# A change to a kernel

A Trainium2 kernel in Tile. Each change is traced through the code before it is run; then its result is given, and at the end why.

## The reference

~~~python
import math
import jax, jax.numpy as jnp
from jax import lax
import numpy as np
D_MODEL = 1024
BATCH = 1
SEQ = 1024
DEPTH = 1
DEC_BATCH = 1
DEC_SEQ = 1024
PAST_LEN = 128
D_MIX = D_MODEL
MLA_HEADS = 4
NOPE_DIM = 128
ROPE_DIM = 64
V_DIM = 128
QK_DIM = NOPE_DIM + ROPE_DIM
Q_LORA = 256
KV_LORA = 128
ROPE_THETA = 10000.0
Q_BLOCK = 128
MLA_WIDTH = MLA_HEADS * V_DIM
FOURIER_WIDTH = D_MIX - MLA_WIDTH
F_GROUPS = 8
F_GROUP_DIM = FOURIER_WIDTH // F_GROUPS
D_IN = Q_LORA + KV_LORA + ROPE_DIM + FOURIER_WIDTH
D_FF = int(math.ceil(8 * D_MODEL / 3 / 256) * 256)
N_MOD = 6
EPS = 1e-6
kernel_name = "hybrid_mla_fnet_adaln_encoder"
def rmsnorm(x, g):
    xf = x.astype(jnp.float32)
    y = xf * lax.rsqrt(jnp.mean(xf * xf, axis=-1, keepdims=True) + EPS)
    return (y * g.astype(jnp.float32)).astype(x.dtype)
def rope_tables(seq):
    pos = jnp.arange(seq, dtype=jnp.float32)
    inv = 1.0 / (ROPE_THETA ** (jnp.arange(0, ROPE_DIM, 2, dtype=jnp.float32) / ROPE_DIM))
    ang = pos[:, None] * inv[None, :]
    return jnp.cos(ang), jnp.sin(ang)
def apply_rope(x, cos, sin):
    half = ROPE_DIM // 2
    xf = x.astype(jnp.float32)
    x1, x2 = xf[..., :half], xf[..., half:]
    out = jnp.concatenate([x1 * cos - x2 * sin, x2 * cos + x1 * sin], axis=-1)
    return out.astype(x.dtype)
def mla_group(q_lat, kv_lat, k_pe, g_q_lat, w_uq, g_kv_lat, w_ukv):
    b, s, _ = q_lat.shape
    cos, sin = rope_tables(s)
    q = (rmsnorm(q_lat, g_q_lat) @ w_uq).reshape(b, s, MLA_HEADS, QK_DIM)
    q_nope, q_pe = q[..., :NOPE_DIM], q[..., NOPE_DIM:]
    q_pe = apply_rope(q_pe, cos[:, None, :], sin[:, None, :])
    kv = (rmsnorm(kv_lat, g_kv_lat) @ w_ukv).reshape(b, s, MLA_HEADS, NOPE_DIM + V_DIM)
    k_nope, v = kv[..., :NOPE_DIM], kv[..., NOPE_DIM:]
    k_pe = apply_rope(k_pe, cos, sin)
    scale = 1.0 / math.sqrt(QK_DIM)
    nb = s // Q_BLOCK
    qn = q_nope.reshape(b, nb, Q_BLOCK, MLA_HEADS, NOPE_DIM).transpose(1, 0, 2, 3, 4)
    qp = q_pe.reshape(b, nb, Q_BLOCK, MLA_HEADS, ROPE_DIM).transpose(1, 0, 2, 3, 4)
    def attend(args):
        qn_b, qp_b = args
        sc = (jnp.einsum('bqhd,bkhd->bhqk', qn_b, k_nope)
              + jnp.einsum('bqhr,bkr->bhqk', qp_b, k_pe)).astype(jnp.float32) * scale
        p = jax.nn.softmax(sc, axis=-1).astype(v.dtype)
        return jnp.einsum('bhqk,bkhd->bqhd', p, v)
    o = lax.map(attend, (qn, qp))
    return o.transpose(1, 0, 2, 3, 4).reshape(b, s, MLA_WIDTH)
def fourier_group(f_in, w_four):
    b, s, _ = f_in.shape
    f = f_in.reshape(b, s, F_GROUPS, F_GROUP_DIM).astype(jnp.float32)
    fr = jnp.real(jnp.fft.fft2(f, axes=(1, 3), norm='ortho')).astype(f_in.dtype)
    out = jnp.einsum('bsgc,gcd->bsgd', fr, w_four)
    return out.reshape(b, s, FOURIER_WIDTH)
def layer(x, c, w_ada, b_ada, g_mix, w_in, g_q_lat, w_uq, g_kv_lat, w_ukv, w_four,
          w_out, g_ffn, w_gate, w_up, w_down):
    mod = jax.nn.silu(c) @ w_ada + b_ada
    sh1, sc1, ga1, sh2, sc2, ga2 = [m[:, None, :] for m in jnp.split(mod, N_MOD, axis=-1)]
    h = rmsnorm(x, g_mix) * (1.0 + sc1) + sh1
    z = h @ w_in
    o1 = Q_LORA
    o2 = o1 + KV_LORA
    o3 = o2 + ROPE_DIM
    q_lat, kv_lat, k_pe, f_in = z[..., :o1], z[..., o1:o2], z[..., o2:o3], z[..., o3:]
    y_mla = mla_group(q_lat, kv_lat, k_pe, g_q_lat, w_uq, g_kv_lat, w_ukv)
    y_four = fourier_group(f_in, w_four)
    mix = jnp.concatenate([y_mla, y_four], axis=-1) @ w_out
    x = x + ga1 * mix
    h2 = rmsnorm(x, g_ffn) * (1.0 + sc2) + sh2
    ffn = (jax.nn.silu(h2 @ w_gate) * (h2 @ w_up)) @ w_down
    return x + ga2 * ffn
def setup_inputs(seed: int = 0) -> dict:
    key = jax.random.key(seed)
    ks = jax.random.split(key, 24)
    f32 = jnp.float32
    def nrm(k, shape, fan_in, mult=1.0):
        return jax.random.normal(k, shape, f32) * (mult * fan_in ** -0.5)
    def gain(k, shape):
        return 1.0 + 0.05 * jax.random.normal(k, shape, f32)
    return {
        "x_prompt": jax.random.normal(ks[0], (BATCH, SEQ, D_MODEL), f32),
        "x_sample": jax.random.normal(ks[1], (DEC_BATCH, DEC_SEQ, D_MODEL), f32),
        "c_prompt": jax.random.normal(ks[2], (BATCH, D_MODEL), f32),
        "c_sample": jax.random.normal(ks[3], (DEC_BATCH, D_MODEL), f32),
        "w_ada": nrm(ks[4], (DEPTH, D_MODEL, N_MOD * D_MODEL), D_MODEL, 0.5),
        "b_ada": 0.02 * jax.random.normal(ks[5], (DEPTH, N_MOD * D_MODEL), f32),
        "g_mix": gain(ks[6], (DEPTH, D_MODEL)),
        "w_in": nrm(ks[7], (DEPTH, D_MODEL, D_IN), D_MODEL),
        "g_q_lat": gain(ks[8], (DEPTH, Q_LORA)),
        "w_uq": nrm(ks[9], (DEPTH, Q_LORA, MLA_HEADS * QK_DIM), Q_LORA),
        "g_kv_lat": gain(ks[10], (DEPTH, KV_LORA)),
        "w_ukv": nrm(ks[11], (DEPTH, KV_LORA, MLA_HEADS * (NOPE_DIM + V_DIM)), KV_LORA),
        "w_four": nrm(ks[12], (DEPTH, F_GROUPS, F_GROUP_DIM, F_GROUP_DIM), F_GROUP_DIM),
        "w_out": nrm(ks[13], (DEPTH, D_MIX, D_MODEL), D_MIX),
        "g_ffn": gain(ks[14], (DEPTH, D_MODEL)),
        "w_gate": nrm(ks[15], (DEPTH, D_MODEL, D_FF), D_MODEL),
        "w_up": nrm(ks[16], (DEPTH, D_MODEL, D_FF), D_MODEL),
        "w_down": nrm(ks[17], (DEPTH, D_FF, D_MODEL), D_FF),
        "g_final": gain(ks[18], (D_MODEL,)),
    }
def reference(x_prompt, x_sample, c_prompt, c_sample, w_ada, b_ada, g_mix, w_in, g_q_lat,
              w_uq, g_kv_lat, w_ukv, w_four, w_out, g_ffn, w_gate, w_up, w_down, g_final):
    def trunk(x, c):
        for l in range(DEPTH):
            x = layer(x, c, w_ada[l], b_ada[l], g_mix[l], w_in[l], g_q_lat[l], w_uq[l],
                      g_kv_lat[l], w_ukv[l], w_four[l], w_out[l], g_ffn[l], w_gate[l],
                      w_up[l], w_down[l])
        return rmsnorm(x, g_final)
    y_prompt = trunk(x_prompt, c_prompt)
    y_sample = trunk(x_sample, c_sample)
    return (y_prompt, y_sample)
_drawn_inputs = setup_inputs
def setup_inputs(seed=0):
    import zlib
    import numpy as np
    out = dict(_drawn_inputs(seed))
    spreads = {}
    factors = {'b_ada': 2.799,
     'g_mix': 6.41,
     'g_q_lat': 8.0,
     'w_uq': 3.144,
     'g_kv_lat': 8.0,
     'g_ffn': 3.898}
    for name, (base, spread) in spreads.items():
        noise = np.random.default_rng([zlib.crc32(name.encode()), seed]).standard_normal(out[name].shape)
        drawn = base * np.exp(spread * noise) if base else spread * noise
        out[name] = __import__('jax').numpy.asarray(drawn.astype(out[name].dtype))
    for name, factor in factors.items():
        out[name] = (out[name] * factor).astype(out[name].dtype)
    return out
~~~

## The kernel

This version passes the check below. Parts that the changes do not touch are left out, as marked.

~~~python
import functools
import math
from contextlib import ExitStack
import numpy as np
import concourse.bass as bass
import concourse.tile as tile
from concourse import mybir
from concourse.masks import make_identity
from concourse._compat import with_exitstack
F32 = mybir.dt.float32
F32R = mybir.dt.float32r
BF16 = mybir.dt.bfloat16
# ... lines 13 to 17 left out
P = 128
D = 1024
N = 1024
NC = D // P
HEADS = 4
# ... lines 23 to 26 left out
KVL = 128
# ... lines 28 to 44 left out
NT = 514
NX = 2 * (NCOS + NNYQ)
@with_exitstack
def hybrid_encoder_kernel(ctx: ExitStack, tc: tile.TileContext, a: dict):
    nc = tc.nc
    here = {}
    def rd(t):
        return t.bitcast(F32)
    def split(hi, lo, src):
        here["a"] = nc.scalar.copy(hi, src).ins
        here["v"] = nc.vector.tensor_tensor(out=lo, in0=src, in1=rd(hi), op=ALU.subtract).ins
# ... lines 56 to 58 left out
    def behind():
        st = ExitStack()
        st.enter_context(tc.issue_after(here["a"]))
        st.enter_context(tc.issue_after(here["v"]))
        return st
# ... lines 64 to 67 left out
    const = ctx.enter_context(tc.tile_pool(name="const", bufs=1))
    tiny = ctx.enter_context(tc.tile_pool(name="tiny", bufs=4))
    dram = ctx.enter_context(tc.tile_pool(name="dram", bufs=1, space=DRAM))
    ident = const.tile([P, P], F32, name="ident")
    make_identity(nc, ident)
    identr = const.tile([P, P], F32R, name="identr")
    nc.vector.tensor_copy(identr, ident)
# ... lines 75 to 96 left out
    ga_d = dram.tile([P, 512], F32, name="ga_d")
# ... lines 98 to 103 left out
    lat_d = [[dram.tile([P, 4, N], F32, name=f"lat_d{s}{i}") for i in range(2)] for s in range(2)]
    ckv_d = [[dram.tile([P, 8, KVL], F32, name=f"ckv_d{s}{i}") for i in range(2)] for s in range(2)]
# ... lines 106 to 118 left out
    def mod_vecs(mr, bank, bT, gT, bcol, gi, sv, shv):
        pt = bank().rearrange("p (a b) -> p a b", a=4)
        for c in range(4):
            nc.tensor.transpose(pt[:, c, :], mr[:, c * P : (c + 1) * P], ident)
# ... lines 123 to 128 left out
    zpool = ExitStack()
# ... lines 130 to 135 left out
    with ExitStack() as st:
        p1b = st.enter_context(ExitStack())
        w2 = p1b.enter_context(tc.tile_pool(name="p1b", bufs=1, side="right", reuse_waits="tile"))
        w = st.enter_context(tc.tile_pool(name="p1", bufs=1, reuse_waits="tile"))
        pp = st.enter_context(tc.tile_pool(name="p1_ps", bufs=8, space=PSUM, reuse_waits="tile"))
        def bank():
            return pp.tile([P, 512], F32, tag="b", name="bank")
        def xtile():
            return w2.tile([P, D], F32, tag="x", name="xt", bufs=4)
        def stile(name):
            return w.tile([P, 512], F32, tag="sk", name=name, bufs=3)
        wuqT = w.tile([P, HEADS, QL], F32, tag="hh0", name="wuqT")
        wq = w2.tile([P, 4, 512], F32, tag="wada", name="wq", bufs=2).rearrange("p a b -> p (a b)")[:, :1536].rearrange("p (a b) -> p a b", a=2)
# ... lines 149 to 155 left out
        lw = w.tile([P, 4, P], F32, name="lw")
        zoc = [w.tile([P, NC, ZOW], F32R, name=f"zoc{i}") for i in range(2)]
        pk = w.tile([P, 2, KVL], F32, tag="kv", name="pk", bufs=2).rearrange("p a b -> p (a b)")[:, :211]
# ... lines 159 to 166 left out
        def wada_tile():
            return w2.tile([P, 4, 512], F32, tag="wada", name="wada", bufs=2)
# ... lines 169 to 175 left out
        def mod_mm(key, c, wt):
            if c == 0:
                mods[key] = bank()
            for n, j in enumerate((2, 3, 0, 1)):
                with tc.issue_after(here["m"]) if n else ExitStack():
                    here["m"] = nc.tensor.matmul(
                        mods[key][32 * j : 32 * j + 32, :], scT[:, c, :], wt[:, j, :], start=(c == 0), stop=(c == NC - 1)).ins
        def mod_row(key):
            mr = stile("modrow")
            nc.vector.tensor_copy(mr, mods.pop(key))
            return mr
# ... lines 187 to 193 left out
        def fold_q(wukT):
            for h in range(HEADS):
                ps = bank().rearrange("p (a b) -> p a b", a=4)
                for c in range(2):
                    nc.tensor.matmul(ps[:, c, :], wuqT[:, h, c * P : (c + 1) * P], wukT[:, h, :], start=True, stop=True)
                    nc.vector.scalar_tensor_tensor(
                        out=wq[:, c, h * P : (h + 1) * P], in0=ps[:, c, :], scalar=gq[:, c : c + 1], in1=gkvr,
# ... lines 201 to 205 left out
        def fold_out(h, wo2, wuvT, outs):
            for g in range(2):
                gs = slice(512 * g, 512 * g + 512)
                ps = bank()
                nc.tensor.matmul(ps, wuvT[:, h, :], wo2[:, h % 2, gs], start=True, stop=True)
                nc.vector.tensor_scalar(out=outs[g], in0=ps, scalar1=gq[:, 2:3], scalar2=None, op0=ALU.mult)
                folded.append((wo_d[:, h, gs], outs[g]))
# ... lines 213 to 216 left out
        def small_weights():
            w4 = w.tile([P, 4, 2, GD], F32, tag="gah0", name="w4")
            nc.sync.dma_start(w4, a["w4"])
            for b in range(2):
                pr = slice(64 * b, 64 * b + 64)
                for k, op in enumerate((ALU.add, ALU.subtract)):
                    nc.vector.tensor_tensor(out=lw[pr, :, 64 * k + 32 * b : 64 * k + 32 * b + 32], in0=w4[pr, :, 0, 0:32],
                                            in1=w4[pr, :, 1, 0:32], op=op)
                nc.vector.tensor_copy(lw[pr, :, 64 + 32 * b], w4[pr, :, 0, 32])
        def extras():
# ... lines 227 to 232 left out
            wo4 = []
            for c in range(NC):
                if c + 1 < NC:
                    nxt = mod_load(c + 1, cols1, wada_tile())
                else:
                    wo4.append(wo_load(2, wada_tile().rearrange("p a b -> p (a b)").rearrange("p (a b) -> p a b", a=2)))
                    bga = stile("bga")
                    nc.sync.dma_start(bga, a["bga"])
                mod_mm(1, c, wt)
                wt = nxt
# ... lines 243 to 251 stand in the diff
                gs = slice(512 * g, 512 * g + 512)
                ga = [w.tile([P, 512], F32, tag=f"gah{s}", name="gah") for s in range(2)]
                for s in range(2):
                    nc.sync.dma_start(ga[s], ga_d[32 * g + s, :].partition_broadcast(P))
                yield
                for c in range(4):
# ... lines 258 to 265 stand in the diff
                        nc.sync.dma_start(wm_d[s][:, c, gs], so)
                        if k == 1:
                            nc.sync.dma_start(
                                wn_d[NNYQ * s : NNYQ * s + NNYQ, gs].rearrange("(k r) n -> r k n", k=3)[4 * i : 4 * i + 4],
                                so[0:97:32, :].unsqueeze(1).broadcast_to([4, 3, 512]))
                    if c % 2 == 1:
                        yield
            yield
        def wz_load(i, t):
            t = t[:, : 4 * DZ].rearrange("p (a b) -> p a b", a=4)
# ... lines 276 to 280 left out
        def prep_wcs(i, wf):
            ps = bank().rearrange("p (a b) -> p a b", a=4)
            for p in range(4):
                nc.tensor.matmul(ps[:, p, :], wf[:, p, (i % 2) * P : (i % 2 + 1) * P], c2, start=True, stop=True)
            for v, sl in ((ps[:, :, 0:64], slice(0, NCOS)), (ps[:, :, 64:128], slice(NZC, NCS))):
# ... lines 286 to 288 left out
                nc.vector.tensor_tensor(out=l, in0=v, in1=rd(h), op=ALU.subtract)
            v = ps[:, :, 64:128:32].unsqueeze(1).broadcast_to([P, 3, 4, 2])
# ... lines 291 to 293 left out
            nc.vector.tensor_tensor(out=l, in0=v, in1=rd(h), op=ALU.subtract)
        pairs = [(s, j) for s in range(2) for j in range(4)]
        st1 = {}
        def x_load(k):
            s, j = pairs[k]
            st1["x", k] = [xtile() for _ in range(2)]
            for u in range(2):
                nc.sync.dma_start(st1["x", k][u], xs[s][rows(j, u), :])
        def xt_load(k):
            s, j = pairs[k]
            st1["hf", k] = w.tile([P, NC, 2, P], F32, tag=("hh0", "hl0")[k % 2], name="xT")
            nc.sync.dma_start(st1["hf", k], a[f"xt{s}"][j].rearrange("p (c u t) -> p c u t", c=NC, u=2))
        def norm(k):
            if ("x", k) not in st1:
                x_load(k)
            ms = tiny.tile([P, 2], F32, name="ms")
            xt = st1["x", k]
            for u in range(2):
                t = xt[u]
                jk = w.tile([P, D], BF16, tag="junk", name="junk", bufs=1)
                nc.scalar.activation(jk, t, AF.Square, scale=1.0 / 32.0, accum_out=ms[:, u : u + 1])
            r = rstd(ms, 2)
            if k > 1:
                st1["r", k] = r
                return
            for u in range(2):
                nc.vector.tensor_scalar(out=xt[u], in0=xt[u], scalar1=r[:, u : u + 1], scalar2=None, op0=ALU.mult)
        def scale_t(k):
            s, j = pairs[k]
            hf = st1["hf", k]
            r = st1.pop(("r", k))
            rr = bank()[:, : 2 * P]
            for u in range(2):
                nc.tensor.transpose(rr[:, u * P : u * P + P], r[:, u : u + 1].broadcast_to([P, P]), ident)
            for g in range(4):
                h = hf[:, 2 * g : 2 * g + 2].rearrange("p c u t -> p c (u t)")
# ... lines 330 to 333 left out
        def flip(k, g):
            s, j = pairs[k]
            if g == 0:
                st1["hf", k] = w2.tile([P, NC, 2, P], F32, tag="hf", name="hf", bufs=1)
                if k == 0:
                    st1["hh", k] = w.tile([P, NC, 2, P], F32R, tag="hh0", name="hh")
                    st1["hl", k] = w.tile([P, NC, 2, P], F32R, tag="hl0", name="hl")
            hf, xt = st1["hf", k], st1["x", k]
            pt = bank().rearrange("p (c u t) -> p c u t", c=2, u=2)
            for c in range(2):
                for u in range(2):
                    cc = 2 * g + c
                    nc.tensor.transpose(pt[:, c, u, :], xt[u][:, cc * P : (cc + 1) * P], ident)
            for c in range(2):
                cc = 2 * g + c
                if k == 0 and cc == 1:
                    nc.vector.tensor_scalar(out=hf[:, cc], in0=pt[:, c], scalar1=s1[s][:, cc : cc + 1],
                                            scalar2=sh1[s][:, cc : cc + 1], op0=ALU.mult, op1=ALU.add)
                    continue
                nc.scalar.activation(hf[:, cc], pt[:, c], AF.Identity, bias=sh1[s][:, cc : cc + 1], scale=s1[s][:, cc : cc + 1])
            if k == 0:
                gs = slice(2 * g, 2 * g + 2)
                split(st1["hh", k][:, gs], st1["hl", k][:, gs], hf[:, gs])
        def evenodd(k, root=None):
            hf = st1.pop(("hf", k))
            eo = []
            if k % 2 == 1:
                both = [w.tile([P, 2, NC, P], F32R, tag=f"h{t}1", name=f"eo{t}") for t in "hl"]
            for i, op in enumerate((ALU.add, ALU.subtract)):
                f = w.tile([P, NC, P], F32, tag="eo", name="eo", bufs=1)
                if k % 2 == 1:
                    fh, fl = both[0][:, i], both[1][:, i]
                else:
                    fh = w.tile([P, NC, P], F32R, tag=f"eoh{i}", name="eoh", bufs=1)
                    fl = w.tile([P, NC, P], F32R, tag=f"eol{i}", name="eol", bufs=1)
                for g in range(2):
                    gs = slice(4 * g, 4 * g + 4)
                    with tc.issue_after(root) if root is not None and i == 1 else ExitStack():
                        nc.gpsimd.tensor_tensor(out=f[:, gs], in0=hf[:, gs, 0, :], in1=hf[:, gs, 1, :], op=op)
                    split(fh[:, gs], fl[:, gs], f[:, gs])
                eo.append((fh, fl))
            st1["eo", k] = eo
        def zproj(k, u):
            hh, hl_ = st1["hh", k], st1["hl", k]
            pz = bank()
            for c in range(NC):
                mm3(pz[:, :DZ], hh[:, c, u, :], hl_[:, c, u, :], wz_h[:, c, :], wz_l[:, c, :], c == 0, c == NC - 1)
            z_out(k, u, pz, stile("lat"))
        def zboth(k, between):
            eo = st1["eo", k]
            pz = [bank() for _ in range(2)]
            for i in range(2):
                for c in range(NC):
                    mm3(pz[i][:, :DZ], eo[i][0][:, c, :], eo[i][1][:, c, :], wz_h[:, c, :], wz_l[:, c, :], c == 0, c == NC - 1)
                if i == 0:
                    between()
# ... lines 390 to 397 stand in the diff
                                               op0=ALU.mult, op1=ALU.add)
            for u in range(2):
                z_out(k, u, sk[u], sk[u])
        def z_out(k, u, pz, sk):
            s, j = pairs[k]
            ti = 4 * u + j
            jk = w.tile([P, D], BF16, tag="junk", name="junk", bufs=1)
            mz = tiny.tile([P, 2], F32, name="mz")
            nc.scalar.activation(jk[:, :QL], pz[:, :QL], AF.Square, scale=1.0 / 16.0, accum_out=mz[:, 0:1])
            here["sq"] = nc.scalar.activation(jk[:, QL : QL + KVL], pz[:, QL : QL + KVL], AF.Square,
                                              scale=1.0 / math.sqrt(KVL), accum_out=mz[:, 1:2]).ins
            rz = rstd(mz, 2)
            kp = pz[:, QL + KVL : DZ]
            t1 = w.tile([P, 2 * ROPE], F32, tag="t1", name="t1", bufs=2)
            nc.vector.tensor_tensor(out=t1[:, :64], in0=kp, in1=ropec[:, ti, :], op=ALU.mult)
            nc.vector.tensor_tensor(out=t1[:, 64:96], in0=kp[:, 32:], in1=ropes[:, ti, :32], op=ALU.mult)
            nc.vector.tensor_tensor(out=t1[:, 96:], in0=kp[:, :32], in1=ropes[:, ti, 32:], op=ALU.mult)
            for d in range(2):
                nc.gpsimd.tensor_tensor(out=sk[:, 384 + 64 * d : 448 + 64 * d], in0=t1[:, :64], in1=t1[:, 64:], op=ALU.add)
            nc.vector.tensor_scalar(out=sk[:, :QL], in0=pz[:, :QL], scalar1=rz[:, 0:1], scalar2=None, op0=ALU.mult)
            nc.vector.tensor_scalar(out=sk[:, QL : QL + KVL], in0=pz[:, QL : QL + KVL], scalar1=rz[:, 1:2],
                                    scalar2=None, op0=ALU.mult)
# ... lines 420 to 439 stand in the diff
            n0, n1 = ((0, NZC), (NZC, NCS))[i]
            pc = bank()
            for c in range(NC):
                mm3(pc[:, : n1 - n0], eo[i][0][:, c, :], eo[i][1][:, c, :], wcs_h[:, c, n0:n1], wcs_l[:, c, n0:n1],
                    c == 0, c == NC - 1)
            z = (zc, zs)[i][s]
            if j % 2 == 0:
                nc.scalar.copy(z[:, j, :], pc[:, : n1 - n0])
            else:
# ... lines 449 to 459 left out
            if i == 1 and j == 0:
                for k in range(2):
                    nc.vector.tensor_copy(zoc[k][:, :, 2 * s : 2 * s + 2], rd(eo[1][k][:, :, 0:2]))
# ... lines 463 to 469 left out
        def wide(tag, shape=(P, 4, 512)):
            return (w2 if tag == "hf" else w).tile(list(shape), F32, tag=tag, name="wide")
# ... lines 472 to 475 left out
        nc.gpsimd.memset(lw, 0.0)
        wuvT = w.tile([P, HEADS, KVL], F32, tag="gah1", name="wuvT")
        nc.sync.dma_start(wuvT, a["wuvT"])
        wo2 = [wo_load(0, wide("hf", (P, 2, D)))]
# ... lines 480 to 486 left out
        def wf_load(q):
            wf.append(w.tile([P, 4, 256], F32, tag=("eoh0", "eol0", "eoh1", "eol1")[q], name="wf", bufs=1))
# ... lines 489 to 494 left out
        wo2.append(wo_load(1, wide("hl1", (P, 2, D))))
        wt.append(mod_load(3, cols0, wada_tile()))
# ... lines 497 to 507 left out
        norm(0)
        wz0 = wz_load(0, wide("hf", (P, 4 * 512)))
# ... lines 510 to 513 left out
        with tc.issue_after(here["m"]):
# ... lines 515 to 523 left out
        for dst, so in folded[4:]:
            nc.sync.dma_start(dst, so)
        nc.sync.dma_start(wq_d, wq)
        for dst, so in folded[:4]:
            nc.sync.dma_start(dst, so)
# ... lines 529 to 533 left out
        mr = w.tile([P, 4, 256], F32, tag="eol1", name="modrow", bufs=1).rearrange("p a b -> p (a b)")[:, :512]
        nc.vector.tensor_copy(mr, mods.pop(0))
        mod_vecs(mr, bank, bT, gT, 0, 0, s1, sh1)
# ... lines 537 to 540 left out
        flip(0, 2)
        flip(0, 3)
        x_load(2)
        with behind():
            norm(1)
        norm1 = here["p"]
        more = extras()
        next(more)
        zproj(0, 0)
        evenodd(0, norm1)
# ... lines 551 to 559 stand in the diff
                flip(1, 1)
            next(more, None)
            latents(0, 0)
            flip(1, 2)
            flip(1, 3)
            next(more, None)
            latents(0, 1)
            next(more, None)
# ... lines 568 to 574 stand in the diff
                if k + 1 < nk:
                    here["l0"] = here["a"], here["v"]
                latents(k, 1)
        def pair(k):
            if k == 0:
                return first_pair()
            if k + 2 < nk:
                xt_load(k + 2)
            if k + 3 < nk:
                x_load(k + 3)
            def prepare():
                scale_t(k + 1)
                if 2 < k + 2 < nk:
                    norm(k + 2)
# ... lines 589 to 607 stand in the diff
        p1b.close()
        P2 = ExitStack()
        wr = P2.enter_context(tc.tile_pool(name="praw", bufs=1, side="right", reuse_waits="tile"))
        tb = [[None] * 2, [None] * 2]
        def raw_tile(name):
            return wr.tile([P, NT], F32, tag="raw", name=name, bufs=8)
        raws = {}
        for k, n in enumerate((NT, 512)):
            for c in range(2):
                raws[k, c] = raw_tile("raw")
                nc.sync.dma_start(raws[k, c][:, :n], a["tcos" if k == 0 else "tsin"][:, c, :])
        tb[0] = [wr.tile([P, 2, NT], F32R, name=f"tb0{i}") for i in range(2)]
        tcor = wr.tile([P, NTE], F32R, name="tcor")
# ... lines 621 to 623 left out
        zxs = [wr.tile([P, NX], F32R, name=f"zx{i}") for i in range(2)]
        split(zxs[0], zxs[1], zx)
        def zcos_split(s):
            z = [wr.tile([P, 4, NCOS], F32R, tag=f"z{i}", name=f"zh{i}", bufs=1) for i in range(2)]
# ... lines 628 to 630 left out
        z0 = zcos_split(0)
        def wm_half(s, g, h, pool):
            wm = [pool.tile([P, 2, 512], F32R, tag=f"wm{i}{g}{h}", name=f"wm{i}{g}{h}", bufs=1) for i in range(2)]
            for c in range(2):
                raw = raw_tile("wraw")[:, :512]
                here["wraw"] = nc.sync.dma_start(raw, wm_d[s][:, 2 * h + c, 512 * g : 512 * g + 512]).ins
                if h == 0:
                    split(wm[0][:, c, :], wm[1][:, c, :], raw)
                else:
                    nc.scalar.activation(wm[0][:, c, :], raw, AF.Copy, scale=cmask[:, 6:7])
# ... lines 641 to 648 stand in the diff
    S = {}
    def add_x(i):
        s, b, g = i // 8, i // 2 % 4, i % 2
        bs = slice(256 * b, 256 * b + 256)
        gs = slice(512 * g, 512 * g + 512)
        pc = tiny.tile([P, 1], F32, name="pc")
        place = nc.gpsimd.tensor_tensor(out=pc, in0=S["rr"], in1=S["rr"], op=ALU.add).ins
        with tc.issue_after(place):
            nc.gpsimd.dma_start(fo_d[s][bs, gs], xs[s][bs, gs], accum_op=ALU.add)
    def half(name):
        return e.tile([P, 512], F32, tag="hv", name=name, bufs=2)
    def load_seq(s, lp=None):
        lat = [(e if s == 0 else lp).tile([P, 2, N], F32R, tag=f"lat{s}{i}", name=f"lat{s}{i}") for i in range(2)]
        ckv = [e.tile([P, 8, KVL], F32R, tag=f"ckv{i}", name=f"ckv{i}", bufs=1) for i in range(2)]
        for i in range(2):
            nc.sync.dma_start(rd(lat[i]), lat_d[s][i][:, 2:4, :])
        for i in range(2):
            nc.sync.dma_start(rd(ckv[i]), ckv_d[s][i])
        S[s] = (lat, ckv)
    def load_q(s, b):
        ql = [e.tile([P, 2, 256], F32R, tag=f"ql{i}", name=f"ql{i}", bufs=2) for i in range(2)]
        for i in range(2):
            nc.sync.dma_start(rd(ql[i]), lat_d[s][i][:, 0:2, 256 * b : 256 * b + 256])
        S["q", s, b] = ql
    def rope_q(s, b, u, bankf):
        ql = S["q", s, b]
        ti = 2 * b + u
# ... lines 676 to 681 left out
        cb = rc[:, ti : ti + 1, :].broadcast_to([P, HEADS, ROPE])
        sb = rs[:, ti : ti + 1, :].broadcast_to([P, HEADS, ROPE])
# ... lines 684 to 687 left out
        sk = e.tile([P, HEADS, P], F32R, tag="sk", name="qsk", bufs=2)
        nc.scalar.copy(sk[:, :, :64], t1[:, 0])
        nc.vector.tensor_tensor(out=sk[:, :, 64:], in0=t1[:, 0], in1=rd(sk[:, :, :64]), op=ALU.subtract)
        S["sk", s, b, u] = sk
    def rope_flip(s, b, u, bankf):
        sk = S.pop(("sk", s, b, u))
        pt = bankf("pqt", F32R)
        for h in range(HEADS):
            nc.tensor.transpose(pt[:, h, :], sk[:, h, :], identr)
        qp = e.tile([P, HEADS, P], F32R, tag="qp", name="qp", bufs=4)
        nc.scalar.copy(qp, rd(pt))
# ... lines 699 to 708 left out
    def stage3_loads():
        for tag, n, bufs in (("qp", 512, 4), ("hv", 512, 2), ("sk", 512, 2), ("gah", 512, 1), ("qa0", 256, 3), ("qa1", 256, 3),
                             ("ckv0", 1024, 1), ("ckv1", 1024, 1), ("ql0", 512, 2), ("ql1", 512, 2), ("rc", 512, 1), ("rs", 512, 1)):
            e.tile([P, n], F32, tag=tag, name=tag, bufs=bufs)
        lat = [e.tile([P, 2, N], F32R, tag=f"lat0{i}", name=f"lat0{i}") for i in range(2)]
# ... lines 714 to 717 left out
        S[0], S["q", 0, 0] = (lat, ckv), ql
        for i in range(2):
            last = nc.sync.dma_start(rd(ql[i]), lat_d[0][i][:, 0:2, 0:256]).ins
        def then(out, in_):
            nonlocal last
            with tc.issue_after(last):
# ... lines 724 to 727 left out
        S["ld2"] = [(rd(lat[i]), lat_d[0][i][:, 2:4, :]) for i in range(2)] + [(rd(ckv[i]), ckv_d[0][i]) for i in range(2)]
        return rc, rs
    E0 = ExitStack()
# ... lines 731 to 733 left out
    with ExitStack() as st:
        early = st.enter_context(ExitStack())
        wa = early.enter_context(tc.tile_pool(name="p2a", bufs=1, reuse_waits="tile"))
        w = st.enter_context(tc.tile_pool(name="p2", bufs=1, side="right", reuse_waits="tile"))
        pp = st.enter_context(tc.tile_pool(name="p2_ps", bufs=8, space=PSUM, reuse_waits="tile"))
# ... lines 739 to 750 left out
        def zsplit(s, zcos=None):
# ... lines 752 to 754 left out
            with behind() if s == 0 else ExitStack():
# ... lines 756 to 758 left out
        def dft(s):
            z = zh.pop(s)
            A = [w.tile([P, 2, NT], F32R, tag=f"A{i}", name=f"A{i}", bufs=1) for i in range(2)]
            B = [w.tile([P, 2, 512], F32R, tag=f"B{i}", name=f"B{i}", bufs=1) for i in range(2)]
            for q in (0, 2, 1) if s == 0 else (0, 1):
# ... lines 764 to 782 left out
                if q == 2:
                    nc.vector.tensor_scalar(out=al, in0=al, scalar1=cmask[:m, 1:2], scalar2=None, op0=ALU.mult)
                    nc.vector.scalar_tensor_tensor(out=nyt[:m], in0=rd(ah), scalar=cmask[:m, 0:1], in1=al,
# ... lines 786 to 796 left out
        def prep_wm(s):
            wms[s] = {}
            for g in range(2):
                gs = slice(512 * g, 512 * g + 512)
# ... lines 801 to 804 left out
                nc.sync.dma_start(wnr[:NY2], wn_d[:, gs])
                halves = [wm0 if (s, g, h) == (0, 0, 0) else wm_half(s, g, h, wr if (g, h) == (0, 0) else w) for h in range(2)]
                nc.scalar.copy(wnh, wnr)
                nc.gpsimd.tensor_tensor(out=wnr, in0=wnr, in1=rd(wnh), op=ALU.subtract)
                nc.gpsimd.tensor_scalar(out=wnr, in0=wnr, scalar1=cmask[:, 3 + 2 * s : 4 + 2 * s], scalar2=None, op0=ALU.mult)
                nc.vector.scalar_tensor_tensor(out=wn, in0=rd(wnh), scalar=cmask[:, 2 + 2 * s : 3 + 2 * s], in1=wnr,
                                               op0=ALU.mult, op1=ALU.add)
                wms[s][g] = halves, wn
        def fourier_out(s, ABn, j, g):
# ... lines 814 to 816 left out
            gs = slice(512 * g, 512 * g + 512)
# ... lines 818 to 834 left out
            for u in range(2):
                here["st"] = nc.sync.dma_start(fo_d[s][rows(j, u), gs], ed[u]).ins
        nyq_split()
        zsplit(0, z0)
        nc.sync.dma_start(rd(wq_l), wq_d)
# ... lines 840 to 846 left out
        with tc.issue_after(mk[0]), tc.issue_after(mk[1]):
            prep_wm(0)
        with tc.issue_after(last_b[0]), tc.issue_after(last_b[1]):
# ... lines 850 to 857 left out
        def mod2(c):
            if c + 3 < NC and c >= 0:
                mod2_load(c + 3)
            if c >= 0:
                if c == 0:
                    chunks["ps"] = bank2()
                wt = chunks.pop(c)
                for j in range(4):
                    nc.tensor.matmul(chunks["ps"][32 * j : 32 * j + 32, :], scT[:, c, :], wt[:, j, :],
# ... lines 867 to 870 left out
        with tc.issue_after(here["wraw"]):
            for c in range(3):
                mod2_load(c)
        for s in range(2):
            for t in range(8):
                with tc.issue_after(S["ld"]) if s == 1 and t < 2 else ExitStack():
                    fourier_out(s, abn, (1, 2, 3, 0)[t % 4], t // 4)
                if s == 1 and t < 4:
                    with tc.issue_after(here["st"]):
                        nc.sync.dma_start(*S["ld2"].pop(0))
                if s == 1 and t == 3:
# ... lines 882 to 884 left out
                    with tc.issue_after(here["a"]):
                        nc.scalar.activation(ex, ex, AF.Exp)
                    with tc.issue_after(here["ed"]):
                        for u in range(2):
                            rope_q(0, 0, u, bank2)
                if s == 1 and t == 5:
                    with tc.issue_after(here["ed"]):
# ... lines 892 to 894 left out
                if s == 0:
                    mod2(t)
                    if t in (4, 6):
                        c = t // 2 - 2
                        with behind():
                            split(wq_h[:, c, :], wq_l[:, c, :], rd(wq_l[:, c, :]))
            if s == 0:
                mr = wa.tile([P, 512], F32, name="modrow2")
                nc.vector.tensor_copy(mr, chunks.pop("ps"))
                abn = dft(1)
                prep_wm(1)
                mod_vecs(mr, bank2, bT, gT, 24, 1, s2, sh2)
                early.close()
                E3 = ExitStack()
# ... lines 909 to 912 left out
    tail = ExitStack()
# ... lines 914 to 925 left out
    def out_proj(s, b, u, g):
        o, x2 = S["o", s, b], S["x2", s, b, u]
        us = slice(u * P, u * P + P)
        gs = slice(512 * g, 512 * g + 512)
        pm = gbank()
        for h in range(HEADS):
            mm3(pm, o[0][:, h, us], o[1][:, h, us], wv[0][:, h, gs], wv[1][:, h, gs], h == 0, h == HEADS - 1)
        here["v"] = nc.vector.tensor_tensor(out=x2[:, gs], in0=x2[:, gs], in1=pm, op=ALU.add).ins
    def norm2(s, b, u, pool):
        r0 = (2 * b + u) * P
        x2 = S.pop(("x2", s, b, u))
# ... lines 937 to 939 left out
        sq = nc.scalar.activation(xn, x2, AF.Square, scale=1.0 / 32.0, accum_out=ms[:, 0:1]).ins
        r = rstd(ms[:, 0:1], 1)
        here["n"] = sq, nc.vector.tensor_scalar(out=xn, in0=x2, scalar1=r[:, 0:1], scalar2=None, op0=ALU.mult).ins
        S["xn", s, b, u] = xn
    def flip_h(s, b, u):
        r0 = (2 * b + u) * P
        xn = S.pop(("xn", s, b, u))
        for g in range(2):
            ht = tl.tile([P, 4, P], F32, tag="ht", name="ht", bufs=2)
            pt = tbank("pht")
            for c in range(4):
                nc.tensor.transpose(pt[:, c, :], xn[:, (4 * g + c) * P : (4 * g + c + 1) * P], ident)
# ... lines 952 to 966 left out
    with ExitStack() as st:
        w = st.enter_context(tc.tile_pool(name="p3", bufs=1, side="right", reuse_waits="tile"))
        pp = st.enter_context(tc.tile_pool(name="p3_ps", bufs=1, space=PSUM, reuse_waits="tile"))
        st.enter_context(E0)
        st.enter_context(E3)
        def scores(s, b, h, u):
            lat = S[s][0]
            qa, qp = S["qa", s, b, h], S["qp", s, b, u]
            us = slice(u * P, u * P + P)
            ps = pp.tile([P, N], F32, tag="s", name="ps_s", bufs=2)
            for g in range(2):
                gs = slice(512 * g, 512 * g + 512)
                o = ps[:, gs]
                nc.tensor.matmul(o, qa[0][:, us], lat[0][:, 0, gs], start=True, stop=False)
                nc.tensor.matmul(o, qa[0][:, us], lat[1][:, 0, gs], start=False, stop=False)
                nc.tensor.matmul(o, qa[1][:, us], lat[0][:, 0, gs], start=False, stop=False)
                nc.tensor.matmul(o, qp[:, h, :], lat[0][:, 1, gs], start=False, stop=False)
                nc.tensor.matmul(o, qp[:, h, :], lat[1][:, 1, gs], start=False, stop=True)
# ... lines 985 to 988 left out
            nc.vector.tensor_reduce(out=mx, in_=ps, axis=AX.X, op=ALU.max)
            ins = nc.vector.tensor_scalar(out=nb, in0=mx, scalar1=-SCALE, scalar2=None, op0=ALU.mult).ins
            if "late" in S:
                first(ins, S.pop("late"))
            p = w.tile([P, N], F32, tag="p", name="p", bufs=3)
            nc.scalar.activation(p, ps, AF.Exp, bias=nb, scale=SCALE, accum_out=sm)
# ... lines 995 to 998 left out
        def flip_p(s, b, h, u):
            p = S.pop(("p", s, b, h, u))
# ... lines 1001 to 1003 left out
            for g in range(2):
                pt = tbank("ppt")
                for c in range(4):
                    nc.tensor.transpose(pt[:, c, :], p[:, (4 * g + c) * P : (4 * g + c + 1) * P], ident)
                split(pth[:, 4 * g : 4 * g + 4, u, :], ptl[:, 4 * g : 4 * g + 4, u, :], pt)
        def values(s, b, h):
            ckv = S[s][1]
            pth, ptl = S.pop(("pt", s, b, h))
# ... lines 1012 to 1020 left out
        def gate_half(s, g):
            S["ga"] = e.tile([P, 512], F32, tag="gah", name="gah")
            nc.sync.dma_start(S["ga"], ga_d[32 * g + s, :].partition_broadcast(P))
        def comb_h(s, c):
# ... lines 1025 to 1029 left out
            with tc.issue_after(here["p"]):
# ... lines 1031 to 1035 left out
        def wv_load(s, g):
            gs = slice(512 * g, 512 * g + 512)
            raw4 = (w if s == 0 else e).tile([P, 4, 512], F32, tag=f"lat{1 - s}{g}", name="wvr4")
            for h in range(HEADS):
                raw = raw4[:, h, :]
                nc.sync.dma_start(raw, wo_d[:, h, gs])
# ... lines 1042 to 1044 left out
        def wv_gate(i):
            h, g = i % 4, i // 4
            with tc.issue_after(here["p"]):
                nc.gpsimd.tensor_tensor(out=S["wv", h, g], in0=S["wv", h, g], in1=S["ga"], op=ALU.mult)
        def wv_split(i):
            h, g = i % 4, i // 4
            gs = slice(512 * g, 512 * g + 512)
            with behind():
                split(wv[0][:, h, gs], wv[1][:, h, gs], S.pop(("wv", h, g)))
        todo = {k: [] for k in range(nit)}
        for g in range(2):
            if g == 0:
                todo[0].append(lambda: gate_half(0, 0))
            todo[0].append(lambda g=g: wv_load(0, g))
            todo[34 + g].append(lambda g=g: gate_half(1, g))
            todo[34 + g].append(lambda g=g: wv_load(1, g))
        for i in range(8):
            todo[39 + i // 2].append(lambda i=i: wv_split(i))
            todo[(4, 4, 5, 5, 6, 6, 7, 7)[i]].append(lambda i=i: wv_gate(i))
            if i == 3:
                todo[5].append(lambda: gate_half(0, 1))
            todo[6 + i // 2].append(lambda i=i: wv_split(i))
        for c, k in enumerate((49, 51, 57, 59)):
            todo[k].append(lambda c=c: comb_h(0, c))
        for i, k in enumerate((6, 8, 10, 12, 17, 18, 19, 25, 26, 27, 33, 34, 35, 41, 42, 43)):
            todo[k].append(lambda i=i: add_x(i))
        for u in range(2):
            todo[60 + u].append(lambda u=u: out_load(1, 2, u))
# ... lines 1073 to 1111 left out
    with ExitStack() as st:
        w = st.enter_context(tc.tile_pool(name="p5", bufs=1, reuse_waits="tile"))
# ... lines 1114 to 1120 left out
        def prep_h(H, s, n):
# ... lines 1122 to 1146 left out
            for i, k in enumerate(HK):
                H[k] = [quad(f"H{k}{j}", F32R) for j in range(2)]
                for c in range(0, 4, n):
# ... lines 1150 to 1154 left out
                    if c + n == 4:
                        raw.pop(k)
# ... lines 1157 to 1175 left out
        def norm3(u, jk=None):
            x2 = S.pop(("x2", 1, 3, u))
# ... lines 1178 to 1184 left out
        def flip2(b, xn, bankf, hts):
            for g in range(4):
                pt = bankf().rearrange("p (c u t) -> p c u t", c=2, u=2)
                for c in range(2):
                    for u in range(2):
                        nc.tensor.transpose(pt[:, c, u, :], xn[u][:, (2 * g + c) * P : (2 * g + c + 1) * P], ident)
# ... lines 1191 to 1199 left out
        next(prep)
        r, wc = S.pop("rgu"), quad("H41")
        after_a, after_v = S.pop("tail")
        with tc.issue_after(after_a), tc.issue_after(after_v):
            next(prep)
            next(prep)
            first(here["a"], S.pop(("tail", 5)))
            first(here["v"], S.pop(("tail", 6)))
            first(here["v"], S.pop(("tail", 2)))
            first(here["v"], S["tail", 4])
            first(here["a"], S.pop(("tail", 7)))
        with tc.issue_after(S.pop(("tail", 4))):
            w0 = sums_w([r[:, 0, :512], r[:, 0, 512:], r[:, 1, :512], r[:, 1, 512:]], lambda i: wc[:, i, :], nc.vector)
            first(here["s"], S["tail", 3])
            with tc.issue_after(S.pop(("tail", 3))):
                next(prep)
                next(prep)
# ... lines 1217 to 1219 left out
        def prep_step(n):
            with tc.issue_after(here["v"]):
                for _ in range(n):
                    next(prep, None)
        for n in range(4):
# ... lines 1225 to 1228 left out
            if n == 1:
                hts = quad("H40")
                flip2(2, [S.pop(("xn", 1, 2, u)) for u in range(2)], lambda: tbank("pht").rearrange("p a b -> p (a b)"),
# ... lines 1232 to 1235 left out
        w5 = st.enter_context(tc.tile_pool(name="p5b", bufs=1, side="right", reuse_waits="tile"))
        pp = st.enter_context(tc.tile_pool(name="p5_ps", bufs=8, space=PSUM, reuse_waits="tile"))
# ... lines 1238 to 1252 left out
        for s in range(2):
# ... lines 1254 to 1295 left out
            def prod(ps, k, wt, first):
                wh, wl = wt
                for c in range(4):
                    cs = slice(c * P, c * P + P)
                    mm3(ps, wh[:, cs], wl[:, cs], H[k][0][:, c, :], H[k][1][:, c, :], first and c == 0, c == 3, not first)
# ... lines 1301 to 1318 left out
            if s == 0:
                wts = [hl(w0[i]) for i in range(4)]
                with behind():
                    for _ in range(2):
                        next(prep)
# ... lines 1324 to 1327 left out
            for n, f in enumerate(order):
# ... lines 1329 to 1337 left out
                def step(j, ps, k, first, src=src):
                    prod(ps, k, cur[j], first)
                    if s == 0 and n == 0:
                        if j == 0:
                            cur.extend(hl(v) for v in w0[4:])
                            w0.clear()
                            S["n3"] = norm3(1, S.pop("jk3").bitcast(BF16))
                        if j < 3:
                            with behind():
                                for _ in range(2):
                                    next(prep, None)
                            if j == 1:
                                with behind():
                                    S.pop("n3")()
# ... lines 1352 to 1355 left out
                        for i in ((), (), (), (0, 1), (2, 3), (4,), (5, 6))[j]:
                            nxt.append(hl(src[i]))
                        if j == 6:
                            flip2(3, [S.pop(("xn", 1, 3, u)) for u in range(2)], bank, lambda g: val())
                    elif s == 1 and n == 0:
                        if j == 2:
                            with tc.issue_after(here["u2"]):
                                S["w1"] = sums_w(src, lambda i: val(), nc.vector)
                        with behind(), tc.issue_after(here["c"]) if j > 1 else ExitStack():
                            for i in ((), (), (0,), (1, 2), (3,), (4,), (5, 6))[j]:
                                nxt.append(hl(S["w1"][i]))
                        if j == 6:
                            S.pop("w1")
                    elif src is not None:
                        nxt.append(hl(src[j]))
                    if s == 0 and n == 1 and j == 2:
                        S.pop("w1", None)
                def pend():
                    if pending:
                        with behind():
                            pending.pop(0)()
# ... lines 1377 to 1412 left out
            for j in range(2):
                nc.sync.dma_start(ga[:, 512 * j : 512 * j + 512], ga_d[64 + 32 * j + s, :].partition_broadcast(P))
            Hn = {} if s == 0 else None
            held = []
            def prep_last():
# ... lines 1418 to 1424 left out
                for f, tag in enumerate(tags):
# ... lines 1426 to 1433 left out
                    raw.pop(f)
                    held.append(q)
# ... lines 1436 to 1439 left out
            def put_next(f):
                next(prep1, None)
# ... lines 1442 to 1446 left out
            def prod2(ps, k, first, last, hook=None):
                for f in range(NF // 2):
# ... lines 1449 to 1455 left out
                    for t in range(4):
                        tt = slice(t * P, t * P + P)
                        mm3(ps[t], ah[:, tt], al[:, tt], bh, bl, first and f == 0, last and f == NF // 2 - 1, not first)
                    if hook is not None:
                        hook(f)
            def resid(v, t, g, ps):
                gs = slice(512 * g[1], 512 * g[1] + 512)
                r0 = 512 * g[0] + P * t
                xr = val()
                nc.sync.dma_start(xr, x2_d[s][r0 : r0 + P, gs])
                nc.vector.tensor_tensor(out=v, in0=(v if ps is None else ps), in1=ga[:, gs], op=ALU.mult)
# ... lines 1467 to 1474 left out
            def last_part(half, t, v, g, ps, z, m=m, me=me, ga=ga):
                nc.vector.tensor_tensor(out=z, in0=ps, in1=ga[:, 512 * g : 512 * g + 512], op=ALU.mult)
# ... lines 1477 to 1479 left out
            def rows_out(v0, v1, half, g, ps, s=s, last_part=last_part):
# ... lines 1481 to 1490 left out
                def at(i):
# ... lines 1492 to 1495 left out
                    if i < 4:
                        rr[i] = last_part(half, i, (v0, v1)[g][i], g, ps[i], val())
                        ps[i] = None
# ... lines 1499 to 1614 left out
def _layout(i):
    slots = _slots()
    sq = {k: np.asarray(v)[0] for k, v in i.items() if k != "g_final"}
# ... lines 1618 to 1664 left out
~~~

## The check

Each version is built for the chip and then run in the instruction-level simulator with its race detector on. The run must end, and the outputs must be finite and agree with the reference within bounds. A version can fail by a data race, a semaphore race, a deadlock, NaN or inf, wrong values, a read of memory that it has not written, or a refusal by the build. The simulator fills memory that was never written with NaN and refuses most reads of bytes that still belong to an earlier tile. Tile gives a tile its slot at its first write; tiles of one tag take their slots in the order in which the code first writes them, while other ready work may be reordered; a deadlock over slots is found when the kernel is built.

## Change 1, to the kernel above

~~~diff
--- before.py
+++ after.py
@@ -243,9 +243,9 @@
                 yield
             mr = mod_row(1)
             add(mr, mr, bga, nc.vector)
-            nc.sync.dma_start(ga_d, mr)
             wo4.append(wo_load(3, wada_tile().rearrange("p a b -> p (a b)").rearrange("p (a b) -> p a b", a=2)))
             yield
+            nc.sync.dma_start(ga_d, mr)
             yield
             yield
             for g in range(2):
@@ -258,8 +258,9 @@
                     k, i = c // 2, c % 2
                     ps = bank()
                     for q in range(2):
-                        nc.tensor.matmul(ps[64 * q : 64 * q + 64, :], lw[:, 2 * i + q, 64 * k : 64 * k + 64], wo4[i][:, q, gs],
-                                         start=True, stop=True)
+                        with tc.issue_after(here["t"]):
+                            nc.tensor.matmul(ps[64 * q : 64 * q + 64, :], lw[:, 2 * i + q, 64 * k : 64 * k + 64], wo4[i][:, q, gs],
+                                             start=True, stop=True)
                     for s in range(2):
                         so = stile("so")
                         nc.vector.tensor_tensor(out=so, in0=ps, in1=ga[s], op=ALU.mult)
@@ -390,8 +391,9 @@
             if k < 2 or k == nk - 1:
                 sk = [stile("lat") for _ in range(2)]
             else:
-                both = w2.tile([P, 2, 512], F32, tag="hf", name="lat2", bufs=1)
-                sk = [both[:, u, :] for u in range(2)]
+                if k == 2:
+                    st1["lat"] = w2.tile([P, 4, 512], F32, tag="hf", name="lat4", bufs=1)
+                sk = [st1["lat"][:, 2 * (k % 2) + u, :] for u in range(2)]
             nc.scalar.activation(sk[1][:, :DZ], pz[0][:, :DZ], AF.Copy, scale=0.5)
             for u in range(2):
                 nc.vector.scalar_tensor_tensor(out=sk[u][:, :DZ], in0=pz[1][:, :DZ], scalar=(0.5, -0.5)[u], in1=sk[1][:, :DZ],
@@ -420,20 +422,28 @@
             kv = w.tile([P, 2, KVL], F32R, tag="kv", name="kv", bufs=2)
             split(kv[:, 0, :], kv[:, 1, :], sk[:, QL : QL + KVL])
             for i in range(2):
-                nc.sync.dma_start(ckv_d[s][i][:, ti, :], rd(kv[:, i, :]))
+                st1.setdefault("st", []).append((ckv_d[s][i][:, ti, :], rd(kv[:, i, :])))
             st1["sk", k, u] = sk
+            if k == 0:
+                flush()
+        def flush():
+            for dst, t in st1.pop("st", ()):
+                nc.sync.dma_start(dst, t)
         def latents(k, u):
             s, j = pairs[k]
             ti = 4 * u + j
             sk = st1.pop(("sk", k, u))
             pl = bank()
-            for c in range(4):
-                nc.tensor.transpose(pl[:, c * P : (c + 1) * P], sk[:, c * P : (c + 1) * P], ident)
+            with tc.issue_after(here["t"]) if k > 0 else ExitStack():
+                for c in range(4):
+                    nc.tensor.transpose(pl[:, c * P : (c + 1) * P], sk[:, c * P : (c + 1) * P], ident)
             lh = w.tile([P, 512], F32R, tag="lh", name="lh", bufs=2)
             ll = w.tile([P, 512], F32R, tag="ll", name="ll", bufs=2)
             split(lh, ll, pl)
             for i, t in enumerate((lh, ll)):
-                nc.sync.dma_start(lat_d[s][i][:, :, ti * P : ti * P + P], rd(t).rearrange("p (a b) -> p a b", a=4))
+                st1.setdefault("st", []).append((lat_d[s][i][:, :, ti * P : ti * P + P], rd(t).rearrange("p (a b) -> p a b", a=4)))
+            if k == 0:
+                flush()
         def fourier_in(k, i):
             s, j = pairs[k]
             eo = st1["eo", k]
@@ -551,9 +561,6 @@
         nk = len(pairs)
         def first_pair():
             zproj(0, 1)
-            with tc.issue_after(here["sq"]), tc.issue_after(here["p"]):
-                norm(2)
-            root2 = here["p"]
             fourier_in(0, 0)
             with tc.issue_after(here["t"]):
                 flip(1, 0)
@@ -568,7 +575,8 @@
             xt_load(2)
             x_load(3)
             fourier_in(0, 1)
-            evenodd(1, root2)
+            evenodd(1)
+            norm(2)
         def late_latents(k):
             if k > 0:
                 latents(k, 0)
@@ -589,19 +597,24 @@
                 evenodd(k + 1)
             if 2 < k < nk - 1:
                 prepare()
-            next(more, None)
+            if k > 2:
+                next(more, None)
             def between():
+                flush()
                 if k < 3:
                     prepare()
-                late_latents(k - 1)
                 next(more, None)
             zboth(k, between)
+            late_latents(k - 1)
+            if k + 1 == nk:
+                st1["wm0"] = wm_half(0, 0, 0, wr)
             next(more, None)
             fourier_in(k, 0)
             next(more, None)
             fourier_in(k, 1)
             if k + 1 == nk:
                 late_latents(k)
+                flush()
         for k in range(nk - 1):
             pair(k)
         assert next(more, 1) == 1
@@ -641,8 +654,8 @@
                     nc.vector.scalar_tensor_tensor(out=wm[1][:, c, :], in0=raw, scalar=cmask[:, 6:7],
                                                    in1=rd(wm[0][:, c, :]), op0=ALU.mult, op1=ALU.subtract)
             return wm
-        wm0 = wm_half(0, 0, 0, wr)
         pair(nk - 1)
+        wm0 = st1.pop("wm0")
         with tc.issue_after(here["l0"][0]), tc.issue_after(here["l0"][1]):
             for c in range(2):
                 split(tb[0][0][:, c, :], tb[0][1][:, c, :], raws[0, c])
~~~

### Trace

1. The hunks, in order.
   - `extras`: the store `nc.sync.dma_start(ga_d, mr)` moves past one `yield`. `mr` has tag `sk`, bufs=3.
   - `extras` matmuls get `tc.issue_after(here["t"])`.
   - `zboth`: for k=2..6 a single tile `st1["lat"]` [P,4,512], tag `hf`, bufs=1, replaces one [P,2,512] tile per k.
   - `z_out`, `latents`: stores from `kv`, `lh` and `ll` (bufs=2 each) go on a list that `flush` drains. For k=0 they drain at once. The `latents` transposes get an issue edge.
   - `first_pair`: `norm(2)` moves to the end, and `root2` goes.
   - `pair`: one `next(more)` goes for k=1,2. `flush` enters `between`. `late_latents(k-1)` moves after `zboth`. `wm_half(0,0,0,wr)` moves into pair 7, and a last `flush` is added.
   - After `pair(nk - 1)`, `wm0` is popped from `st1`.

2. Is `ga_d` still written before it is read? After `mr` come a `yield`, the store, two more `yield`s, and only then the reads `ga_d[32 * g + s, :]`. The store is traced first, so the tracked read-after-write remains. The rows used in phase 5 are read later still.

3. Can `mr` lose its slot during the longer life? Resumes of `extras` now number one at the start, three in `first_pair`, and three in each of pairs 1 and 2 (5-7, 8-10). The mod loop yields eight times. With no yield in the unseen start, resume 8 (in `between` of pair 2) makes `bga`, and resume 9, after `zboth(2)` and `late_latents(1)`, makes `mr`.
   The `sk` tiles in order are lat(1,1), lat(1,0), `bga`, `mr`. `mr` takes a slot whose last reader, the transposes of `latents(1,0)`, is already traced. Further unseen yields only make it later. Pairs 2 to 6 no longer make an `sk` tile in `zboth`, and the `so` tiles come after the store. This closes.

4. Does `assert next(more, 1) == 1` still hold? The resumes before it are 4 + 3 + 3 + 4·4 = 26, against 28 before. Visible yields are 8 in the mod loop, 3 after it, 2·(1+2) = 6 in the g loop, and 1 at the end: 18. The unseen lines 227 to 232 are six lines, so more than eight yields would be needed to break the assertion, unlikely in so few lines before a loop. All `wm_d` and `wn_d` stores are therefore traced by about resume 18, in pair 4 or soon after, ahead of `wm_half` in pair 7.

5. `st1["lat"]`: its size is 4·512 = 2048 floats, equal to `hf` at NC·2·P = 2048, so the tag does not grow. The previous `hf` tile is hf(1), last read by `evenodd(1)`, which is traced in pair 0.
   - k=2 writes slices 0,1; then `late_latents(1)` reads the old stiles.
   - k=3 writes slices 2,3, then `late_latents(2)` reads 0,1.
   - k=4 writes 0,1, which were read in pair 3; then 2,3 are read.
   - k=6 writes 0,1.
   - k=7 uses stiles, then `late_latents(6)` reads 0,1.

   No slice is overwritten before its trace-order reader. Each is written over 512 columns by `z_out` (0:256, 256:384, 384:512) before the transpose.

6. Pair 7 reads that tile after `p1b.close()`. Do `wr` tiles overwrite it? A tile's release depends on all its accessors, so a `praw` tile on those bytes must wait for the transposes. The old version likewise read the k=6 tile after the close.
   Is there now a cycle, given that the transposes issue after `here["t"]`? The line setting `here["t"]` is unseen; it names an already traced matmul. `zboth(7)` needs eo(7) and `wz_h`, and nothing it visibly reads is a `praw` tile. `wm_half`, which needs `praw`, is traced after `late_latents(6)`. No cycle appears.

7. Deferred `kv` stores: `z_out(k,0)` and `z_out(k,1)` fill two slots, and `between` of pair k+1 flushes before `z_out(k+1,0)` makes a third. For k=7 the flush in its `between` covers k=6. This closes.

8. Deferred `lh`/`ll` stores: in pair k, `late_latents(k-1)` makes two of each, and pair k+1 flushes in `between` before the next two. Pair 7 is different: `late_latents(6)` makes two, then `late_latents(7)` makes two more, and `flush` is traced only afterwards. Is that a slot deadlock?
   The write of lh(7,0) needs the release of lh(6,0), which needs the DMA reading lh(6,0). That DMA needs only the split of latents(6,0) and touches columns of `lat_d` disjoint from lh(7,0)'s. It does not depend on lh(7,0), and the visible lines put no issue edge on it. Slots are handed out while scheduling, and ready work may be reordered, so the store can go first. The release covers accessors traced later. There is no cycle, though this leans on the store being scheduled ahead of code traced earlier.

9. Are stored values intact at flush? The list keeps the tile views, and each tile is held until its DMA reads it. `lat_d` and `ckv_d` are read in `load_seq`, `load_q` and `stage3_loads`, all after the pair 7 flush. The k=0 stores drain inside `z_out` and `latents`. `st1.pop("st", ())` tolerates an empty list, as in pair 1.

10. `norm(2)` now follows `x_load(3)`. The x tiles have 4 slots: x(2) takes those of x(0) and x(3) those of x(1), freed by `flip(1, ...)`, already traced. `r` for k=2 is stored before `scale_t(2)` in pair 1. `evenodd(1)` with `root=None` takes the plain branch. The removed edges were ordering only; data dependencies stay tracked.

11. `wm_half` in pair 7: `wr`, `raw_tile` and `wm_half` are bound before `pair(nk - 1)` runs. The visible raw tiles are 4 + 2 ≤ 8. `wm0` is popped before `prep_wm` uses it. `here["l0"]` is set in `late_latents(6)`, before the `tb` splits use it.

12. The added PE edges point from new matmuls or transposes to earlier PE instructions. `bank` tiles keep their code order: the two pz, then the pl tiles, within 8 banks. Groups and start flags are unchanged, so sums are unchanged.

13. Weighing: no race or value fault has a line behind it. The riskiest new access is the write of lh(7,0) traced before the store of lh(6,0). It closes because that store depends only on its own split and the release waits on it. The remaining risk is a slot deadlock at build; the forecast is a pass.

Verdict before the run: it passes the check (chance of passing: 77 in 100).

### Result

The version passed the check.

## Why change 1 passed

A near version produced NaN or inf:

~~~text
NonfiniteError: lat_d10_92 has 131072 nan elements, 50%
~~~

From that version to this one:

~~~diff
--- before.py
+++ after.py
@@ -615,4 +615,5 @@
             if k + 1 == nk:
                 late_latents(k)
+                flush()
         for k in range(nk - 1):
             pair(k)
~~~

Except for pair 0, which flushes at once, stores of latents are no longer issued where they are made: `z_out` and `latents` append them to `st1["st"]`, and only `flush` turns the list into DMAs. The `flush()` in `between` of a pair drains what earlier code queued. Pair 7 has no successor, so stores queued after its `between` depend on the `flush()` after its `late_latents(k)`.

The near version lacks exactly that call. Left in the list are the `lat_d` stores of pairs 6 and 7, since `late_latents(k - 1)` now follows `zboth`, and pair 7's `ckv_d` stores. Both pairs have s=1, with j=2 and j=3. At two values of u each, that is 4 of 8 blocks of 128 columns, or half of N, never written. The message says `lat_d10_92` has 131072 NaN, 50%. The slice `lat_d[s][i][:, 2:4, :]` has 128·2·1024 = 262144 elements, and half is 131072. The reader is likely `load_seq` for s=1; the message does not name it.

The deciding rule comes from the check's text and the message: memory never written holds NaN. The passing version's call puts every queued store before those reads in program order, and Tile's dependency tracking holds them. The `lh`/`ll` slots, bufs=2, needed in pair 7 before their stores are traced, caused no deadlock at build.

On a chip. No chip run of this version is shown, and a pass in the simulator leaves that open.

The trace in hindsight. The forecast was right. Steps 8 and 9 decided it: step 9 places the reads "after the pair 7 flush", the very call the near version lacks, though the trace never says what its loss would cost. Recounted: 26 resumes against 28, 18 visible yields, 2048 floats for `hf`. Step 4 rested on left-out lines 227 to 232, and step 10 on where x(1) was first loaded, which is not printed. Step 6 rested on the unseen line that sets `here["t"]`. The pass settles these doubts and step 8's slot doubt for the build and the simulator only. Step 13 ranks the `lh` slot first; the near run shows the final drain as the place that breaks.

To carry over. When a change queues stores for a later flush, list what is still queued after the last trip's regular flush and find the call that drains it before the first read. Also check that the queued tiles' slots can be released before the next tiles of their tag are written.
